# A change to a kernel

A Trainium2 kernel in raw Bass. Each change is traced through the code before it is run; then its result is given, and at the end why.

## The inputs

From the reference program:

~~~python
D_MODEL = 1024
BATCH = 1
SEQ = 256
DEPTH = 1
SB_HEADS = 8
SB_HEAD_DIM = 64
SB_WIDTH = SB_HEADS * SB_HEAD_DIM
SB_BLOCK = 128
POOL_WINDOWS = (2, 4, 8, 16)
POOL_GROUPS = 4
POOL_GROUP_DIM = 64
POOL_WIDTH = POOL_GROUPS * POOL_GROUP_DIM
GM_GROUPS = 4
GM_GROUP_DIM = 64
GM_WIDTH = GM_GROUPS * GM_GROUP_DIM
GM_CHUNK = 128
N_BRANCH = 3
D_FF = 4 * D_MODEL
RMS_EPS = 1e-6
IN_SIZES = (SB_WIDTH, SB_WIDTH, SB_WIDTH, POOL_WIDTH, GM_WIDTH, GM_WIDTH, N_BRANCH * D_MODEL)
D_IN = sum(IN_SIZES)
IN_SPLITS = tuple(int(s) for s in np.cumsum(IN_SIZES)[:-1])
DEPTH_2 = 2
N_MIXERS = 2
N_CONV_LAYERS = (DEPTH_2 + 1) // 2
N_ATTN_LAYERS = DEPTH_2 // 2
N_HEADS = 16
HEAD_DIM = D_MODEL // N_HEADS
MOBA_BLOCK = 256
MOBA_TOP_K = 3
Q_CHUNK = 64
CONV_WIDTH = 31
D_FF_2 = 4 * D_MODEL
N_MOD = 6
EPS = 1e-6
_drawn_inputs = setup_inputs
def setup_inputs(seed=0):
    out = dict(first_inputs(seed))
    for name, value in second_inputs(seed + 1).items():
        if name != "x":
            out[name + "_2"] = value
    return out
def setup_inputs(seed=0):
    import zlib
    import numpy as np
    out = dict(_drawn_inputs(seed))
    spreads = {}
    factors = {'gm_gain': 4.664,
     'b_spatial': 3.01,
     'mix_norm_g_2': 3.805,
     'conv_b_in_2': 8.0,
     'conv_dw_b_2': 8.0,
     'conv_ln_g_2': 4.692,
     'conv_ln_b_2': 8.0,
     'conv_b_out_2': 8.0,
     'attn_q_norm_g_2': 8.0,
     'attn_k_norm_g_2': 8.0}
    for name, (base, spread) in spreads.items():
        noise = np.random.default_rng([zlib.crc32(name.encode()), seed]).standard_normal(out[name].shape)
        drawn = base * np.exp(spread * noise) if base else spread * noise
        out[name] = __import__('jax').numpy.asarray(drawn.astype(out[name].dtype))
    for name, factor in factors.items():
        out[name] = (out[name] * factor).astype(out[name].dtype)
    return out
~~~

## The kernel

This version passes the check below. Parts that the changes do not touch are left out, as marked.

~~~python
from contextlib import ExitStack
import numpy as np
import concourse.bass as bass
from concourse import mybir
ALU = mybir.AluOpType
ACT = mybir.ActivationFunctionType
AX = mybir.AxisListType
F32 = mybir.dt.float32
F32R = mybir.dt.float32r
I32 = mybir.dt.int32
P = 128
SEQ = 256
TT = SEQ // P
D = 1024
KT = D // P
UNIT = 2048
RING = 4
EPS = 1e-6
RSQRT_MAGIC = 1597463007.0
HD = 64
SB_HEADS = 8
AT_HEADS = 16
TAPS = 31
PAD = TAPS - 1
SCALE = HD ** -0.5
# ... lines 26 to 33 left out
U_QKV, U_WO = 105, 117
# ... lines 35 to 71 left out
def build_kernel(nc, x, w_in, w_pool, pool_scale, gm_gain, w_spatial, b_spatial, w_br_sb, w_br_pool,
# ... lines 73 to 78 left out
    with ctx:
# ... lines 80 to 94 left out
        hi = place("hi", [P, RING, UNIT], F32R)
        lo = place("lo", [P, RING, UNIT], F32R)
        X = place("X", [P, TT, D])
        hTh = place("hTh", [P, KT, SEQ], F32R)
        hTl = place("hTl", [P, KT, SEQ], F32R)
# ... lines 100 to 104 left out
        stat = place("stat", [P, 352])
        zero_r = place("zero_r", [P, P], F32R)
        qk_gain = place("qk_gain", [P, 2])
# ... lines 108 to 159 left out
        Qs = big("Qs", 0, [P, TT, D])
        Ks = big("Ks", 8192, [P, TT, D])
        Vs = big("Vs", 16384, [P, TT, D])
        aS = hid_area("aS", 0, [P, 4, 2, 384])
        aT = big("aT", 24576, [P, 2, 2, 384])
        qT2 = ada_area("qT2", 0, [P, KT, SEQ])
        kT2 = ada_area("kT2", 8192, [P, KT, SEQ])
        ps = ctx.enter_context(nc.psum_tensor("ps", [P, 8, 512], F32))
        ident = cst[:, C_ID:C_ID + P]
# ... lines 169 to 173 left out
        dist = cst[:, C_DIST:C_DIST + 3 * P]
# ... lines 175 to 182 left out
        lo_made = sem("lo_made")
        used = sem("used")
# ... lines 185 to 224 left out
        hT_hi = sem("hT_hi")
        hT_lo = sem("hT_lo")
# ... lines 227 to 278 left out
        qk_kept = sem("qk_kept")
        qk_sq = sem("qk_sq")
        qk_ss = sem("qk_ss")
        qk_n = sem("qk_n")
        qk_tr = sem("qk_tr")
        qk_T = sem("qk_T")
        s_z = sem("s_z")
        s_arg = sem("s_arg")
        s_max = sem("s_max")
        s_exp = sem("s_exp")
        s_recip = sem("s_recip")
        s_p = sem("s_p")
        s_tr = sem("s_tr")
        s_pT = sem("s_pT")
        s_o = sem("s_o")
# ... lines 294 to 300 left out
        def split_lo(dve, n, slot, turn=False):
# ... lines 302 to 306 left out
        def act_step(act, u, j=None):
            act.wait_ge(used, u + 1)
            if not isinstance(u, int) or u + RING < N_UNITS:
                split_hi(act, u + RING, slot_of(u, j))
        def dve_step(dve, u, j=None, turn=False):
            if not isinstance(u, int) or u + RING < N_UNITS:
                split_lo(dve, u + RING, slot_of(u, j), turn)
        def slot_of(u, j):
            return (u if j is None else j) % RING
        def load(sp, n, src, j=None):
# ... lines 317 to 323 left out
        def unit_w(pe, u, j, act_h, act_l, k0, bank, first, nk=4):
            slot = slot_of(u, j)
            pe.wait_ge(lo_made, u + 1)
            wh = hi[:, slot].rearrange("p (k n) -> p k n", k=nk)
            wl = lo[:, slot].rearrange("p (k n) -> p k n", k=nk)
# ... lines 329 to 337 left out
        def unit_w_by_k(pe, units, k0, banks, fill, nk=4):
# ... lines 339 to 360 left out
        def unit_x_by_k(pe, u, k0, outs, fill):
            pe.wait_ge(lo_made, u + 1)
            wh = hi[:, slot_of(u, None)].rearrange("p (k n) -> p k n", k=4)
            wl = lo[:, slot_of(u, None)].rearrange("p (k n) -> p k n", k=4)
# ... lines 365 to 374 left out
        def mm(pe, o, lhs, rhs, start=False):
            return nc.tensor.matmul(o, lhs, rhs, start=start, stop=False, skip_group_check=True)
        def unit_x(pe, u, j, act_h, act_l, k0, outs, first, nk=4, cols=512, final=False, need=None, tail=None):
            slot = slot_of(u, j)
            pe.wait_ge(lo_made, u + 1)
            wh = hi[:, slot].rearrange("p (k n) -> p k n", k=nk)
            wl = lo[:, slot].rearrange("p (k n) -> p k n", k=nk)
            def products(o, tt, n, start, need=None):
                t = slice(tt * P, (tt + 1) * P)
                for k in range(nk):
                    if need is not None:
                        pe.wait_ge(hT_lo, need + k0 + k + 1)
                    mm(pe, o, act_h[:, k0 + k, t], wh[:, k, n], start and k == 0)
                    mm(pe, o, act_l[:, k0 + k, t], wh[:, k, n])
                    last = mm(pe, o, act_h[:, k0 + k, t], wl[:, k, n])
                return last
            if tail is not None:
                products(outs(0, 0), 0, slice(0, cols), first).then_inc(tile0_done, 1)
                products(outs(1, 0)[:, 0:SEQ], 1, slice(0, SEQ), first).then_inc(tile1_half, 1)
                products(ps[:, tail, 0:SEQ], 1, slice(SEQ, cols), True).then_inc(used, 1)
                return
            parts = UNIT // nk // cols
            for tt in range(TT):
                for c in range(parts):
                    last = products(outs(tt, c), tt, slice(c * cols, (c + 1) * cols), first,
                                    need if tt == 0 and c == 0 else None)
                if final and tt == 0:
                    last.then_inc(tile0_done, 1)
            last.then_inc(used, 1)
        def unit_by_tile(pe, u, k0):
            slot = slot_of(u, None)
            pe.wait_ge(lo_made, u + 1)
            wh = hi[:, slot].rearrange("p (k n) -> p k n", k=2)
            wl = lo[:, slot].rearrange("p (k n) -> p k n", k=2)
# ... lines 409 to 418 left out
        ROW_BANK = (3, 3, 3, 3, 3, 5)
        WARM_BANK = (2, 6, 2, 2, 5, 3)
        TAIL_BANK = (None, None, 6, 5, 3, 5)
# ... lines 422 to 435 left out
        def merged_act(act, fill, b):
            for k in range(KT):
                act.wait_ge(tr_done, 4 * fill + k // 2 + 1)
                nc.scalar.activation(hTh[:, k], tr_bank(k), ACT.Identity, bias=0.0,
                                     scale=1.0).then_inc(hT_hi, 1)
# ... lines 441 to 463 left out
        def hT_act(act, norm, bias=None):
# ... lines 465 to 467 left out
            for k in range(KT):
# ... lines 469 to 471 left out
                if bias is None:
                    ins = nc.scalar.activation(hTh[:, k], whole[:, k], ACT.Copy)
                else:
                    ins = nc.scalar.activation(hTh[:, k], whole[:, k], ACT.Identity, bias=bias(k))
# ... lines 476 to 480 left out
        def hT_dve(dve, norm, b, scale, bias=None):
            bank = ps[:, ROW_BANK[norm], 0:SEQ]
# ... lines 483 to 487 left out
            for kk in range(KT):
# ... lines 489 to 495 left out
                if bias is None:
                    ins = nc.vector.tensor_tensor(hTl[:, kk], whole[:, kk], hTh[:, kk].bitcast(F32),
                                                  ALU.subtract)
                else:
                    ins = nc.vector.scalar_tensor_tensor(out=hTl[:, kk], in0=whole[:, kk], scalar=bias(kk),
# ... lines 501 to 506 left out
        def link(dve, ins):
            links["dve"] += 1
            ins.then_inc(dve_chain, 1)
            dve.wait_ge(dve_chain, links["dve"])
# ... lines 511 to 540 left out
        def ss_col(post, c, tt=0, n=1):
            at = 4 * post + 2 * c + tt
            return stat[:, at:at + n]
        def rstd_col(post, tt=0, n=1):
            at = 8 + 2 * post + tt
            return stat[:, at:at + n]
        def first_col(post, tt, n=1):
            at = 32 + 2 * post + tt
            return stat[:, at:at + n]
        PART_SS = stat[:, 36:37]
# ... lines 551 to 574 left out
        def norm_act(act, norm, free, bias=None):
            def square_x(tt, c):
                nc.scalar.activation(junk_act[:, tt, c], halves(X, tt)[c], ACT.Square,
                                     scale=D ** -0.5, accum_out=ss_col(0, c, tt)).then_inc(ss_act, 1)
# ... lines 579 to 592 left out
            else:
# ... lines 594 to 603 left out
                nc.scalar.activation(junk_act[:, 1, 1, 0:SEQ], X[:, 1, 512:768], ACT.Square,
                                     scale=D ** -0.5, accum_out=PART_SS).then_inc(ss_act, 1)
# ... lines 606 to 614 left out
        def norm_dve(dve, norm, scale=None, between=lambda: None):
# ... lines 616 to 648 left out
        def stay_warm(n, bank=7, by=None):
            for _ in range(n):
                nc.tensor.matmul(ps[:, bank, 0:P], ident if by is None else by, ident if by is None else by,
                                 start=True, stop=True)
# ... lines 653 to 683 left out
        def y_bank(tt, c, base=0):
            return ps[:, base + 2 * tt + c]
# ... lines 686 to 695 left out
        def post_act(act, which, last):
            nc.scalar.preload_act_table_set(LN_EXP)
            for tt, c in QUARTERS:
# ... lines 699 to 701 left out
                nc.scalar.activation(junk_act[:, tt, c], y_bank(tt, c), ACT.Square,
                                     scale=D ** -0.5, accum_out=ss_col(1, c, tt)).then_inc(ss_post, 1)
# ... lines 704 to 731 left out
        def gated_dve(dve, which, last, row, scale=None, base=0, between=lambda: None):
# ... lines 733 to 759 left out
        def keep_row(act, layer, i):
            act.wait_ge(row_bc, 2 * layer + i + 1)
            nc.scalar.activation((row_a, row_b)[i][:], pair(6).rearrange("p b n -> p (b n)"),
                                 ACT.Copy).then_inc(row_kept, 1)
        def hid(t, c):
            return t[:, 4 * (c % 2):4 * (c % 2) + 4]
        def mlp_pe(pe, m):
# ... lines 767 to 774 left out
            def first(u, j, kept):
# ... lines 776 to 778 left out
            def second(par_, u, j, chunk, after=(None, None), final=False):
                pe.wait_ge(hid_lo, chunk)
                for h in range(2):
                    unit_x(pe, u + h, j + h, hid(hidh, par_), hid(hidl, par_), 0,
                           lambda tt, c, h=h: y_bank(tt, h), False, final=final and h == 1,
                           tail=TAIL_BANK[2 * m + 1] if final and h == 1 else None)
# ... lines 785 to 809 left out
        def mlp_act(act, m):
# ... lines 811 to 814 left out
            def hi_of(par_, chunk):
                act.wait_ge(sq_done, chunk + 1)
                nc.scalar.activation(hid(hidh, par_).rearrange("p k n -> p (k n)"), sqr[:],
                                     ACT.Copy).then_inc(hid_hi, 1)
            act_step(act, u0)
            act.wait_ge(used, u0 + 2)
# ... lines 821 to 823 left out
            def body(u, s, js, chunk):
                for j in js:
                    if j % 4 == 1 and j < len(js) - 1:
                        act.wait_ge(used, u + (j + 1))
# ... lines 828 to 846 left out
        ADA_MID = [(11, 0, 11), (12, 1, 6)]
# ... lines 848 to 856 left out
        def mid_load(pool, q, h):
            at = 2 * q + h
            _, layer, c = ADA_MID[q]
            pool.wait_ge(ada_step, STEPS_BEFORE_MID + 4 * at - (0 if at else 4))
            src = rows3(ada_w_2[layer])[:, 4 * h:4 * h + 4, c * 512:c * 512 + 512]
            pool.dma_start(ada_raw[:, 0], src).then_inc(mid_landed, 16)
        def ada_load(sp, chunk, h):
            number, layer, c = chunk
            sp.wait_ge(ada_step, number * 8 + (4 * h + 4))
            src = rows3(ada_w_2[layer])[:, 4 * h:4 * h + 4, bass.ds(c * 512, 512)]
            sp.dma_start(ada_raw[:, h], src).then_inc(ada_landed[h], 16)
# ... lines 868 to 881 left out
        def ada_half(dve, number, h, rows, acc):
            for k in range(4):
                step = number * 8 + (8 + 4 * h + k)
                w, s = rows[:, k], cond[:, 4 * h + k:4 * h + k + 1]
                if h == 0 and k == 0:
                    ins = nc.vector.tensor_scalar(acc[:], w, s, None, ALU.mult)
                else:
                    dve.wait_ge(ada_step, step)
                    ins = nc.vector.scalar_tensor_tensor(out=acc[:], in0=w, scalar=s, in1=acc[:],
                                                         op0=ALU.mult, op1=ALU.add)
                ins.then_inc(ada_step, 1)
# ... lines 893 to 895 left out
        def ada_keep(dve, chunk, bank=6):
# ... lines 897 to 899 left out
            nc.vector.tensor_tensor(modT[:, at], ps[:, bank, 0:4], ada_bT[:, at], ALU.add).then_inc(ada_kept, 1)
# ... lines 901 to 938 left out
        def mlp_sp(sp, m, w1, w2, ada_free):
            u0 = U_MLP[m]
            v1, v2 = rows3(w1), rows3(w2)
            def first(n, j, c, h):
# ... lines 943 to 952 left out
            for h in range(2):
                first(u0 + 2 + h, u0 + 2 + h, 1, h)
            for h in range(2):
                second(u0 + 4 + h, u0 + 4 + h, 0, h)
            with nc.sync.Fori(0, 3, 1) as i:
                n, s = 8 * i + (u0 + 6), u0 + 6
                for j in range(8):
                    c = 2 * i + (2, 1, 3, 2)[j // 2]
                    (first, second)[j // 2 % 2](n + j, s + j, c, j % 2)
# ... lines 962 to 967 left out
        qsq = big("qsq", 24576, [P, TT, 512])
        PAIRS = AT_HEADS // 2
        query_tiles = (slice(0, P), slice(P, 384))
        softmax_rows = [(i, c) for c in query_tiles for i in range(2)]
        def s_col(pair_, j, n):
            at = 320 + 16 * (pair_ % 2) + j
            return stat[:, at:at + n]
# ... lines 975 to 986 left out
        def taps_in(c):
            return taps_landed[c % 3], 16 * N_TAP_DMAS * (c // 3 + 1)
        def conv_lo(dve, k):
            dve.wait_ge(cs_y, k + 1)
            dve.wait_ge(hT_hi, 32 + k + 1)
            nc.vector.tensor_tensor(hTl[:, k], cxc[:, k], hTh[:, k].bitcast(F32),
                                    ALU.subtract).then_inc(hT_lo, 1)
        def chunk_bank(g):
# ... lines 995 to 1000 stand in the diff
            for name, src in which:
                at, n = PARAMS[name]
                if at < P:
                    v = src.rearrange("a (k p) -> (a k) p", p=P)
                    eng.dma_start(prow[at:at + n, 0], v).then_inc(landed, 16)
        def parameters_landed(eng):
            eng.wait_ge(par_in[0], 16 * 5)
            eng.wait_ge(par_in_pool, 16 * (N_PAR_DMAS[0] - 5))
        block = ctx.enter_context(nc.Block())
        @block.sync
        def _(sp):
            sp.dma_start(cst[:, 0:P], consts[:, 0:P]).then_inc(ident_in, 16)
            for tt in range(TT):
                sp.dma_start(X[:, tt], x[0, tt * P:(tt + 1) * P, :]).then_inc(x_in[tt], 16)
# ... lines 1015 to 1017 left out
            def misc_loads():
# ... lines 1019 to 1021 left out
                for g in range(4):
                    r = slice(HD * (g % 2), HD * (g % 2) + HD)
                    sp.dma_start(bsp[r, g // 2], b_spatial[0, g].partition_broadcast(HD)).then_inc(misc_in, 16)
                    sp.dma_start(wpd[r, g // 2, r], w_pool[0, g]).then_inc(misc_in, 16)
                for i, g in enumerate((attn_q_norm_g_2, attn_k_norm_g_2)):
                    for half in range(2):
                        sp.dma_start(qk_gain[HD * half:HD * half + HD, i:i + 1],
                                     g.rearrange("a d -> d a")).then_inc(qk_gain_in, 16)
            win = rows3(w_in[0])
            for c in range(4):
                for h in range(2):
# ... lines 1033 to 1043 left out
                    elif 2 * c + h >= 5:
# ... lines 1045 to 1109 left out
            for tt in range(TT):
                sp.wait_ge(x_ver, 2 * 5 + tt + 1)
                sp.dma_start(out[0, tt * P:(tt + 1) * P, :], X[:, tt]).then_inc(out_sem, 16)
            sp.wait_ge(out_sem, 32)
        @block.tensor
        def _(pe):
# ... lines 1116 to 1118 left out
            def first_parameters():
                parameters_landed(pe)
                nc.tensor.transpose(ps[:, 0, 0:N_MISC], prow[0:N_MISC, 0],
                                    ident[0:N_MISC, 0:N_MISC]).then_inc(par_tr, 1)
# ... lines 1123 to 1160 left out
            def suffix(h):
# ... lines 1162 to 1167 left out
                mm(pe, ps[:, 6, SEQ:384], tri, t[:, SEQ:384]).then_inc(sfx_done, 1)
            def values(h):
# ... lines 1170 to 1176 left out
                mm(pe, ps[r, 7, at + P:at + SEQ], vS[:, 1, v], a[:, SEQ:384]).then_inc(av_done, 1)
            for s in range(12):
                g = s // 2
                bank = chunk_bank(g)
# ... lines 1181 to 1226 left out
            def square(first, b, between):
                for c in range(2):
                    if c:
                        between()
                    for h in range(2):
# ... lines 1232 to 1234 left out
                        unit_x(pe, first + 2 * c + h, None, hTh, hTl, 4 * h,
                               lambda tt, _, c=c: y_bank(tt, c), h == 0, final=h == 1)
            def square_by_rows(first, b):
                for h in range(2):
                    for c in range(2):
                        unit_x(pe, first + 2 * h + c, None, hTh, hTl, 4 * h,
                               lambda tt, _, c=c: y_bank(tt, c), h == 0, need=8 * b if c == 0 else None,
                               tail=TAIL_BANK[2] if c == 1 and h == 1 else None)
# ... lines 1243 to 1251 left out
            def conv_in(c):
# ... lines 1253 to 1258 left out
                for h in range(2):
                    unit_w(pe, units[h], None, hTh, hTl, 0, chunk_bank(c) + h, True, nk=8)
            def conv(c):
                pe.wait_ge(*taps_in(c))
                for kk in range(2):
                    pe.wait_ge(sel_made, 2 * c + kk + 1)
                    for q in range(TAP_GROUPS):
                        for j in range(STRIPS):
                            last = mm(pe, ps[CH * j:CH * j + CH, 4 + c, kk * SEQ:(kk + 1) * SEQ],
                                      dw_sel[:, kk, q, j], taps4[:, c % 3, kk, j, 4 * q:4 * q + SEQ], q == 0)
                    last.then_inc(conv_pe, 1)
            def moments(c):
                for k in (2 * c, 2 * c + 1):
                    pe.wait_ge(cs_xc, k + 1)
                    mm(pe, ps[:, 4, 0:SEQ], ones, cacc[:, k], k == 0)
                for k in (2 * c, 2 * c + 1):
                    pe.wait_ge(cs_sq, k + 1)
                    last = mm(pe, ps[:, 4, SEQ:2 * SEQ], ones, cxc[:, k])
# ... lines 1277 to 1287 left out
            for k in range(2):
                last = mm(pe, ps[:, 4, 0:SEQ], ones, cacc[:, k], k == 0)
# ... lines 1290 to 1295 left out
            moments(1)
            pe.wait_ge(ada_kept, MID_FIRST + 2 + 1)
            conv(3)
            moments(2)
            moments(3).then_inc(cs_sum, 1)
            stay_warm(30)
            square_by_rows(U_COUT, 4)
            norm_pe(pe, 3)
# ... lines 1304 to 1387 stand in the diff
        def _(act):
            parameters_in(act, PAR_SRC[:5], par_in[0])
            nc.scalar.preload_act_table_set(LN_EXP)
            norm_act(act, 0, None)
            for n in range(2, RING):
                split_hi(act, n, n)
            act.wait_ge(par_ok, 1)
            nc.scalar.activation(cond[:, 8:16], par("c", 0, 8), ACT.Sigmoid).then_inc(cond_sig, 1)
            act_step(act, 0)
            act_step(act, 1)
            nc.scalar.activation(qT[:].rearrange("p k n -> p (k n)"),
                                 pair(0).rearrange("p b n -> p (b n)"), ACT.Copy).then_inc(qkv_kept, 1)
            for u in range(2, 8):
                act_step(act, u)
            act.wait_ge(ada_step, 8 + 8 * 2)
            nc.scalar.activation(vS[:], pair(4), ACT.Copy).then_inc(qkv_kept, 1)
            def gelu(x, dst):
                nc.scalar.activation(dst, x, ACT.Gelu_apprx_tanh).then_inc(gelu_done, 1)
            nc.scalar.preload_act_table_set(GELUS)
            act.wait_ge(pad_ok, 1)
            nc.scalar.activation(pp[:, :, 16:16 + SEQ], ps[:, 0].rearrange("p (k n) -> p k n", k=2),
                                 ACT.Copy).then_inc(p_kept, 1)
            gelu(ps[:, 1], gu[:].rearrange("p k n -> p (k n)"))
            act_step(act, 8)
            gelu(ps[:, 2], gv[:].rearrange("p t n -> p (t n)"))
            nc.scalar.preload_act_table_set("natural_log_exp_and_others")
            def softplus(h):
# ... lines 1415 to 1420 left out
                nc.scalar.activation(t, ps[:, 4 + h % 2, 0:384], ACT.Abs, scale=SCALE).then_inc(abs_done, 1)
                act.wait_ge(abs_done, h + 1)
                link_act(act, nc.scalar.activation(t, t, ACT.Exp, scale=-1.0))
                nc.scalar.activation(t, t, ACT.Ln, bias=1.0).then_inc(soft_done, 1)
            def o_split(k, bank, cols):
                nc.scalar.activation(hidh[:, k], ps[:, bank, cols], ACT.Copy).then_inc(o_hi, 1)
            for s in range(12):
                if s == 11:
                    act.wait_ge(used, U_GATE + 12)
                    nc.scalar.activation(gate[:, 5], pair(chunk_bank(5)), ACT.Copy).then_inc(gate_kept, 1)
                act_step(act, U_GATE + s)
                if s < SB_HEADS:
                    softplus(s)
                if 1 <= s < SB_HEADS + 1:
# ... lines 1435 to 1437 left out
                    nc.scalar.activation(a, a, ACT.Exp).then_inc(a_done, 1)
# ... lines 1439 to 1442 left out
                if s % 2 and s < 11:
                    g = s // 2
                    nc.scalar.activation(gate[:, g], pair(chunk_bank(g)), ACT.Copy).then_inc(gate_kept, 1)
            act.wait_ge(o_val, 1)
            for k in range(2):
                nc.scalar.activation(hidh[:, 6 + k], gt[:, 0, k * SEQ:(k + 1) * SEQ], ACT.Copy).then_inc(o_hi, 1)
            act.wait_ge(mix_done, 1)
            for k in range(2):
                nc.scalar.activation(hidh[:, 4 + k], ps[:, 5, k * SEQ:(k + 1) * SEQ], ACT.Copy,
                                     scale=par("pool_scale", k)).then_inc(o_hi, 1)
# ... lines 1453 to 1457 left out
            act.wait_ge(used, U_BR)
# ... lines 1459 to 1470 left out
            for c in range(4):
                act_step(act, U_CIN + 2 * c)
                act.wait_ge(used, U_CIN + 2 * c + 2)
                for i in range(2):
                    if c >= 2:
                        act.wait_ge(u_ok, 2 * (c - 2) + i + 1)
                    nc.scalar.activation(csg[:, c % 2, i], ps[:, chunk_bank(c) + 1, i * SEQ:(i + 1) * SEQ],
                                         ACT.Sigmoid, bias=par("conv_b_in", 8 + 2 * c + i)).then_inc(glu_sig, 1)
                act_step(act, U_CIN + 2 * c + 1)
                if c == 0:
                    keep_row(act, 0, 0)
                if c == 2:
                    act.wait_ge(conv_pe, 2)
                    for k in range(2):
                        nc.scalar.activation(cacc[:, k], ps[:, 4, k * SEQ:(k + 1) * SEQ], ACT.Identity,
                                             bias=par("conv_dw_b", k)).then_inc(conv_kept, 1)
            nc.scalar.preload_act_table_set(LN_EXP)
            act.wait_ge(first_sum, 1)
            nc.scalar.activation(cmean[:], ps[:, 4, 0:SEQ], ACT.Copy, scale=1.0 / SEQ).then_inc(first_mean, 1)
            for k in range(KT):
                act.wait_ge(cs_xc, k + 1)
                nc.scalar.activation(cxc[:, k], cacc[:, k], ACT.Square).then_inc(cs_sq, 1)
            act.wait_ge(cs_sum, 1)
            act.wait_ge(var_ok, 1)
            nc.scalar.activation(ctmp[:], ps[:, 4, 0:SEQ], ACT.Square, scale=1.0 / D).then_inc(shift_ok, 1)
            nc.scalar.activation(cshift[:], ps[:, 4, 0:SEQ], ACT.Copy, scale=1.0 / D).then_inc(shift_ok, 1)
            act.wait_ge(var_ok, 2)
            link_act(act, nc.scalar.activation(crstd[:], cvar[:], ACT.Ln))
            nc.scalar.activation(crstd[:], crstd[:], ACT.Exp, scale=-0.5).then_inc(ln_guess, 1)
            nc.scalar.preload_act_table_set(SILUS)
            for k in range(KT + 1):
                if k < KT:
                    act.wait_ge(cs_ln, k + 1)
                    nc.scalar.activation(cxc[:, k], cxc[:, k], ACT.Silu,
                                         bias=par("conv_ln_b", k)).then_inc(cs_y, 1)
                if k:
                    act.wait_ge(cs_y, k)
                    nc.scalar.activation(hTh[:, k - 1], cxc[:, k - 1], ACT.Copy).then_inc(hT_hi, 1)
            for u in range(U_COUT, U_COUT + 2):
                act_step(act, u)
            mod_norm(3, U_COUT + 4, 0, 3)
            mlp_act(act, 1)
            mod_norm(4, U_QKV, 1, 0)
            def keep_qkv(c, between=lambda: None):
# ... lines 1515 to 1559 stand in the diff
            mlp_act(act, 2)
        @block.vector
        def _(dve):
            nc.vector.sem_inc(ada_step, 8)
            nc.vector.sem_inc(ada_kept, 1)
            nc.vector.sem_inc(relu_done, 1)
            norm_dve(dve, 0)
            dve.wait_ge(par_tr, 1)
            nc.vector.tensor_copy(pcol[:, 0:N_MISC], ps[:, 0, 0:N_MISC]).then_inc(par_ok, 1)
# ... lines 1569 to 1575 left out
            for u in range(8):
                if u in (2, 3, 5, 6):
                    ada_unit(dve, *((0, 0), (0, 1), (), (1, 0), (1, 1))[u - 2])
                dve_step(dve, u)
# ... lines 1580 to 1588 left out
                if u == 3:
                    dve.wait_ge(used, 4)
                    nc.vector.tensor_copy(kT[:].rearrange("p k n -> p (k n)"),
                                          pair(2).rearrange("p b n -> p (b n)")).then_inc(kT_kept, 1)
            ada_keep(dve, ADA_IN[1])
            dve_step(dve, 8)
            def gating_norm():
                dve.wait_ge(gelu_done, 2)
                dve.wait_ge(misc_in, 16 * N_MISC_DMAS)
                for tt in range(TT):
                    link(dve, nc.vector.scalar_tensor_tensor(out=gv_sq[:], in0=gv[:, tt], scalar=1.0,
                                                             in1=gv[:, tt], op0=ALU.mult, op1=ALU.mult,
                                                             accum_out=stat[:, tt:tt + 1]))
# ... lines 1602 to 1626 left out
            for s in range(12):
                dve_step(dve, U_GATE + s)
                if 1 <= s < SB_HEADS + 1:
# ... lines 1630 to 1632 left out
                    nc.vector.tensor_tensor(t3, t3, ps[:, 6, 0:384], ALU.add).then_inc(arg_done, 1)
# ... lines 1634 to 1660 left out
            for c in range(2):
                dve.wait_ge(used, U_BR + c + 1)
# ... lines 1663 to 1666 left out
            dve.wait_ge(used, U_BR + 3)
            dve.wait_ge(gate_sig, 6)
            for c in range(2):
                g = gate[:, 2 + c]
                nc.vector.tensor_tensor(g, g, pair(4 + 2 * c), ALU.mult).then_inc(product_ok, 1)
            for c in range(2):
                for tt in range(TT):
                    dve.wait_ge(*((br_tile, 2 * c + tt + 1) if 2 * c + tt < 3 else (used, U_BR + 4)))
# ... lines 1675 to 1677 left out
                    nc.vector.tensor_tensor(gate[:, c, tt], gate[:, c, tt], g, ALU.add).then_inc(merged, 1)
# ... lines 1679 to 1745 left out
            nc.vector.tensor_scalar(cvar[:], ps[:, 4, SEQ:2 * SEQ], 1.0 / D, EPS, ALU.mult,
                                    ALU.add).then_inc(var_ok, 1)
# ... lines 1748 to 1758 left out
            link(dve, nc.vector.scalar_tensor_tensor(out=crstd[:], in0=ctmp[:], scalar=1.5, in1=crstd[:],
                                                     op0=ALU.add, op1=ALU.mult))
# ... lines 1761 to 1771 left out
            for h in range(2):
                ada_unit(dve, ADA_HEAD[1][0], h, skip(1))
                dve_step(dve, U_COUT + h, turn=h == 0)
            dve.wait_ge(pool_x, 1)
            dve.wait_ge(row_kept, 1)
            mod_scales(0, 3)
            gated_dve(dve, 2, U_COUT + 3, row_a, lambda k: mod_scale(0, 3, k),
                      between=lambda: ada_keep(dve, ADA_HEAD[1], 7))
            mod_hT(3, 5, 0, 3, U_COUT + 3)
            mlp_dve(dve, 1)
            mod_scales(1, 0)
# ... lines 1783 to 1796 stand in the diff
                    at = 32 * (c // 2)
                    cut = [slice(base + at, base + at + 32) for base in (128, 64, 256, 192)]
                    rsqrt(dve, *(stat[:, q] for q in cut), HD)
                    src = (Qs, Ks)[c // 2]
                    for cc in range(2):
                        for tt in range(TT):
                            v = src[:, tt, cc * 512:(cc + 1) * 512].rearrange("p (h d) -> p h d", d=HD)
                            m = 128 + at + 16 * cc + 8 * tt
# ... lines 1805 to 1837 stand in the diff
            dve.wait_ge(row_kept, 3)
            gated_dve(dve, 4, U_WO + 3, row_a, lambda k: mod_scale(1, 3, k), base=4)
            mod_hT(5, 8, 1, 3, U_WO + 3)
            mlp_dve(dve, 2)
            dve.wait_ge(row_kept, 4)
            gated_dve(dve, 5, U_MLP[2] + 31, row_b)
        @block.gpsimd
        def _(pool):
            nc.gpsimd.memset(zero_r[:].bitcast(F32), 0.0).then_inc(zero_ok, 1)
# ... lines 1847 to 1853 left out
            src = pp
            for g, w in enumerate(WINDOWS):
                dst, at = (pa, pb)[g % 2], w - 1
                link_pool(pool, nc.gpsimd.tensor_tensor(dst[:, :, at:], src[:, :, at:],
                                                        src[:, :, at - w // 2:16 + SEQ - w // 2], ALU.add))
                r = slice(HD * (g % 2), HD * (g % 2) + HD)
                link_pool(pool, nc.gpsimd.tensor_tensor(pool_mean[r, g // 2], dst[r, g // 2, 16:],
                                                        inv[r, g // 2], ALU.mult))
                src = dst
            nc.gpsimd.tensor_tensor(pp[:, :, 16:], pool_mean[:], pp[:, :, 16:],
                                    ALU.subtract).then_inc(pool_in, 1)
            for c in range(2):
                pool.wait_ge(product_ok, c + 1)
                nc.gpsimd.tensor_tensor(gate[:, c], gate[:, c], gate[:, 2 + c], ALU.add).then_inc(two_merged, 1)
# ... lines 1868 to 1899 left out
            for k in range(PAIRS):
                pool.wait_ge(s_recip, k + 1)
                for j, c in enumerate(query_tiles):
                    a = aS[:, k % 4, :, c]
                    y = s_col(k, 12 + 2 * j, 2).unsqueeze(2).broadcast_to([P, 2, c.stop - c.start])
                    nc.gpsimd.tensor_tensor(a, a, y, ALU.mult).then_inc(s_p, 1)
# ... lines 1906 to 1927 left out
~~~

## The check

Each version is built for the chip and then run in the instruction-level simulator with its race detector on. The run must end, and the outputs must be finite and agree with the reference within bounds. A version can fail by a data race, a semaphore race, a deadlock, NaN or inf, wrong values, a read of memory that it has not written, or a refusal by the build. The simulator fills memory that was never written with NaN and refuses most reads of bytes that still belong to an earlier tile.

## Change 1, to the kernel above

~~~diff
--- before.py
+++ after.py
@@ -995,6 +995,10 @@
             return 2 * (g % 2)
         def pair(bank):
             return ps[:, bank:bank + 2]
+        QKV_BANK = (0, 2, 0, 2, 4, 0)
+        QK_BANK = ((6, 7, 0, 1), (2, 3, 6, 7))
+        def value_bank(k):
+            return ((4, 6) if k < 4 else (0, 1))[k % 2]
         def row(v, n=D):
             return v.partition_broadcast(P)
         def parameters_in(eng, which, landed):
@@ -1304,84 +1308,109 @@
             mlp_pe(pe, 1)
             norm_pe(pe, 4)
             def qkv(c, between=lambda: None):
-                if c >= 2:
+                if 2 <= c < 4:
                     pe.wait_ge(qk_kept, c - 1)
                 for h in range(2):
                     if c == 0:
                         unit_x_by_k(pe, U_QKV + h, 4 * h, lambda tt: ps[:, tt], 6)
                         continue
                     unit_x(pe, U_QKV + 2 * c + h, None, hTh, hTl, 4 * h,
-                           lambda tt, _: ps[:, chunk_bank(c) + tt], h == 0)
+                           lambda tt, _: ps[:, QKV_BANK[c] + tt], h == 0)
                     if h == 0:
                         between()
-            def qk_transposes(src, first):
-                pe.wait_ge(qk_n, 1 + first // 4)
+            def unit_tile(u, tt, k0, o, first, need=None):
+                slot, t = slot_of(u, None), slice(tt * P, (tt + 1) * P)
+                pe.wait_ge(lo_made, u + 1)
+                wh = hi[:, slot].rearrange("p (k n) -> p k n", k=4)
+                wl = lo[:, slot].rearrange("p (k n) -> p k n", k=4)
+                for k in range(4):
+                    if need is not None:
+                        pe.wait_ge(hT_lo, need + k0 + k + 1)
+                    mm(pe, o, hTh[:, k0 + k, t], wh[:, k], first and k == 0)
+                    mm(pe, o, hTl[:, k0 + k, t], wh[:, k])
+                    last = mm(pe, o, hTh[:, k0 + k, t], wl[:, k])
+                if tt == TT - 1:
+                    last.then_inc(used, 1)
+            def qk_transposes(src, which):
+                pe.wait_ge(qk_n, which + 1)
                 for f in range(4):
-                    if first + f >= 2:
-                        pe.wait_ge(qk_T, first + f - 1)
                     for k in (2 * f, 2 * f + 1):
                         for tt in range(TT):
                             at = (k % 2) * SEQ + tt * P
-                            last = nc.tensor.transpose(ps[:, 6 + f % 2, at:at + P],
+                            last = nc.tensor.transpose(ps[:, QK_BANK[which][f], at:at + P],
                                                        src[:, tt, k * P:(k + 1) * P], ident)
                     last.then_inc(qk_tr, 1)
             def first_unit_done():
                 gate_row(pe, 1, 0)
+            def q_transposes():
+                pe.wait_ge(qk_kept, 3)
+                qk_transposes(Qs, 0)
             qkv(0)
             qkv(1, first_unit_done)
             pe.wait_ge(row_kept, 3)
             qkv(2)
             qkv(3)
-            qkv(4)
-            qk_transposes(Qs, 0)
-            qkv(5, lambda: qk_transposes(Ks, 4))
-            def out_unit(h, c):
-                unit_x(pe, U_WO + 2 * h + c, None, hTh, hTl, 4 * h,
-                       lambda tt, _: y_bank(tt, c, 4), h == 0, need=56 if c == 0 else None,
-                       tail=TAIL_BANK[4] if c == 1 and h == 1 else None)
-            for s in range(PAIRS + 4):
+            qkv(4, q_transposes)
+            pe.wait_ge(qk_kept, 4)
+            pe.wait_ge(qk_T, 2)
+            qk_transposes(Ks, 1)
+            pe.wait_ge(qk_T, 4)
+            def last_values(h, tt):
+                unit_tile(U_QKV + 10 + h, tt, 4 * h, ps[:, tt], h == 0)
+            def out_tile(c, tt):
+                unit_tile(U_WO + c, tt, 0, y_bank(tt, c, 4), True, need=56 if c == 0 and tt == 0 else None)
+            def pair_scores(s):
+                if s == 0:
+                    pe.wait_ge(qk_T, 8)
+                    pe.wait_ge(qk_kept, 5)
+                else:
+                    pe.wait_ge(s_arg, 2 * s)
+                for i in range(2):
+                    b, r = 5 + 2 * i, slice(HD * i, HD * i + HD)
+                    mm(pe, ps[:, b, 0:P], qT2[r, s, 0:P], kT2[r, s, 0:P], True)
+                    mm(pe, ps[:, b, P:384], qT2[r, s, P:SEQ], kT2[r, s, :]).then_inc(s_z, 1)
+            def pair_transposes(k):
+                pe.wait_ge(s_p, 2 * k + 2)
+                if k:
+                    pe.wait_ge(s_pT, k)
+                for i in range(2):
+                    for q in range(3):
+                        c = slice(q * P, (q + 1) * P)
+                        last = nc.tensor.transpose(ps[:, 2 + i, c], aS[:, k % 4, i, c], ident)
+                last.then_inc(s_tr, 1)
+            def pair_values(k):
+                pe.wait_ge(s_pT, k + 1)
+                if k % 4 >= 2:
+                    pe.wait_ge(hT_lo, 56 + k - 1)
+                elif k >= 4:
+                    pe.wait_ge(qk_kept, 6)
+                o = ps[:, value_bank(k)]
+                for i in range(2):
+                    r, v = slice(HD * i, HD * i + HD), slice((2 * k + i) * HD, (2 * k + i + 1) * HD)
+                    mm(pe, o[r, 0:SEQ], Vs[:, 0, v], aT[:, k % 2, i, 0:SEQ], True)
+                    last = mm(pe, o[r, P:SEQ], Vs[:, 1, v], aT[:, k % 2, i, SEQ:384])
+                last.then_inc(s_o, 1)
+            filler = {0: (0, 0), 1: (0, 1), 2: (1, 0), 4: (1, 1)}
+            for s in range(PAIRS + 3):
+                if s in filler:
+                    last_values(*filler[s])
                 if s < PAIRS:
-                    if s == 0:
-                        pe.wait_ge(qk_T, 8)
-                    if s >= 2:
-                        pe.wait_ge(s_arg, 2 * (s - 1))
-                    for i in range(2):
-                        b, r = 4 + 2 * (s % 2) + i, slice(HD * i, HD * i + HD)
-                        mm(pe, ps[:, b, 0:P], qT2[r, s, 0:P], kT2[r, s, 0:P], True)
-                        mm(pe, ps[:, b, P:384], qT2[r, s, P:SEQ], kT2[r, s, :]).then_inc(s_z, 1)
-                if s == 0:
-                    pe.wait_ge(qk_kept, 5)
-                if s < 2:
-                    stay_warm((8, 4)[s], bank=1)
-                if 3 <= s < PAIRS + 3:
-                    k = s - 3
-                    pe.wait_ge(s_p, 2 * k + 2)
-                    if k == 0:
-                        pe.wait_ge(qk_kept, 6)
-                    else:
-                        pe.wait_ge(s_pT, k)
-                    for i in range(2):
-                        for q in range(3):
-                            c = slice(q * P, (q + 1) * P)
-                            last = nc.tensor.transpose(ps[:, 2 + i, c], aS[:, k % 4, i, c], ident)
-                    last.then_inc(s_tr, 1)
-                if s >= 4:
-                    k = s - 4
-                    pe.wait_ge(s_pT, k + 1)
-                    if k >= 2:
-                        pe.wait_ge(hT_lo, 56 + k - 1)
-                    for i in range(2):
-                        r, v = slice(HD * i, HD * i + HD), slice((2 * k + i) * HD, (2 * k + i + 1) * HD)
-                        mm(pe, ps[r, k % 2, 0:SEQ], Vs[:, 0, v], aT[:, k % 2, i, 0:SEQ], True)
-                        last = mm(pe, ps[r, k % 2, P:SEQ], Vs[:, 1, v], aT[:, k % 2, i, SEQ:384])
-                    last.then_inc(s_o, 1)
-                if s == PAIRS + 1:
+                    pair_scores(s)
+                elif s == PAIRS:
+                    out_tile(0, 0)
+                elif s == PAIRS + 1:
+                    out_tile(0, 1)
+                else:
                     pe.wait_ge(s_arg, AT_HEADS)
-                    out_unit(0, 0)
-                if s == PAIRS + 2:
-                    out_unit(0, 1)
-            out_unit(1, 0)
-            out_unit(1, 1)
+                    out_tile(1, 0)
+                if 2 <= s < PAIRS + 2:
+                    pair_transposes(s - 2)
+                if s >= 3:
+                    pair_values(s - 3)
+            out_tile(1, 1)
+            for c in range(2):
+                unit_x(pe, U_WO + 2 + c, None, hTh, hTl, 4, lambda tt, _, c=c: y_bank(tt, c, 4), False,
+                       need=56 if c == 0 else None, tail=TAIL_BANK[4] if c == 1 else None)
             norm_pe(pe, 5)
             mlp_pe(pe, 2)
         @block.scalar
@@ -1515,45 +1544,57 @@
                 act_step(act, U_QKV + 2 * c)
                 between()
                 act_step(act, U_QKV + 2 * c + 1)
+                if c:
+                    act.wait_ge(qk_ss, c)
+                nc.scalar.activation(qsq[:], pair(QKV_BANK[c]), ACT.Square).then_inc(qk_sq, 1)
+                copy_qkv(c)
+            def copy_qkv(c):
                 dst = (Qs, Ks, Vs)[c // 2]
-                if c < 4:
-                    if c:
-                        act.wait_ge(qk_ss, c)
-                    nc.scalar.activation(qsq[:], pair(chunk_bank(c)), ACT.Square).then_inc(qk_sq, 1)
-                nc.scalar.activation(dst[:, :, (c % 2) * 512:(c % 2 + 1) * 512], pair(chunk_bank(c)),
+                nc.scalar.activation(dst[:, :, (c % 2) * 512:(c % 2 + 1) * 512], pair(QKV_BANK[c]),
                                      ACT.Copy).then_inc(qk_kept, 1)
-            def keep_T(dst, i, first):
+            def keep_T(dst, which):
                 for f in range(4):
-                    act.wait_ge(qk_tr, first + f + 1)
+                    act.wait_ge(qk_tr, 4 * which + f + 1)
                     nc.scalar.activation(dst[:, 2 * f:2 * f + 2].rearrange("p k n -> p (k n)"),
-                                         ps[:, 6 + f % 2], ACT.Copy,
-                                         scale=qk_gain[:, i:i + 1]).then_inc(qk_T, 1)
+                                         ps[:, QK_BANK[which][f]], ACT.Copy,
+                                         scale=qk_gain[:, which:which + 1]).then_inc(qk_T, 1)
+            def pair_exps(k):
+                act.wait_ge(s_max, k + 1)
+                for j, (i, c) in enumerate(softmax_rows):
+                    a = aS[:, k % 4, i, c]
+                    nc.scalar.activation(a, a, ACT.Exp, scale=SCALE, bias=s_col(k, 4 + j, 1),
+                                         accum_out=s_col(k, 8 + j, 1)).then_inc(s_exp, 1)
             keep_qkv(0)
             keep_qkv(1, lambda: keep_row(act, 1, 0))
             keep_qkv(2)
             keep_qkv(3)
             act.wait_ge(qk_gain_in, 64)
-            keep_qkv(4)
-            keep_T(qT2, 0, 0)
-            keep_qkv(5, lambda: keep_T(kT2, 1, 4))
-            for s in range(1, PAIRS + 5):
-                if s < PAIRS + 1:
-                    k = s - 1
-                    act.wait_ge(s_max, k + 1)
-                    for j, (i, c) in enumerate(softmax_rows):
-                        a = aS[:, k % 4, i, c]
-                        nc.scalar.activation(a, a, ACT.Exp, scale=SCALE, bias=s_col(k, 4 + j, 1),
-                                             accum_out=s_col(k, 8 + j, 1)).then_inc(s_exp, 1)
-                if 3 <= s < PAIRS + 3:
-                    k = s - 3
+            act_step(act, U_QKV + 8)
+            keep_T(qT2, 0)
+            act.wait_ge(used, U_QKV + 10)
+            copy_qkv(4)
+            keep_T(kT2, 1)
+            act_step(act, U_QKV + 9)
+            for s in range(PAIRS + 3):
+                if 2 <= s < PAIRS + 2:
+                    k = s - 2
                     act.wait_ge(s_tr, k + 1)
                     if k >= 2:
                         act.wait_ge(s_o, k - 1)
                     nc.scalar.activation(aT[:, k % 2], ps[:, 2:4, 0:384], ACT.Copy).then_inc(s_pT, 1)
-                if s >= 5:
-                    k = s - 5
+                if s == 4:
+                    act.wait_ge(used, U_QKV + 12)
+                    copy_qkv(5)
+                if s < PAIRS:
+                    pair_exps(s)
+                if s == 0:
+                    act_step(act, U_QKV + 10)
+                if s >= 3:
+                    k = s - 3
                     act.wait_ge(s_o, k + 1)
-                    nc.scalar.activation(hTh[:, k], ps[:, k % 2, 0:SEQ], ACT.Copy).then_inc(hT_hi, 1)
+                    nc.scalar.activation(hTh[:, k], ps[:, value_bank(k), 0:SEQ], ACT.Copy).then_inc(hT_hi, 1)
+                if s == 4:
+                    act_step(act, U_QKV + 11)
             for u in range(U_WO, U_WO + 2):
                 act_step(act, u)
             mod_norm(5, U_WO + 4, 1, 3)
@@ -1783,14 +1824,13 @@
             dve.wait_ge(row_kept, 2)
             gated_dve(dve, 3, U_MLP[1] + 31, row_b, lambda k: mod_scale(1, 0, k))
             mod_hT(4, 6, 1, 0, U_MLP[1] + 31)
-            for c in range(6):
+            for c in range(4):
                 for h in range(2):
                     dve_step(dve, U_QKV + 2 * c + h)
-                if c < 4:
-                    dve.wait_ge(qk_sq, c + 1)
-                    nc.vector.tensor_reduce(stat[:, 64 + 16 * c:80 + 16 * c].rearrange("p (t h) -> p t h", t=TT),
-                                            qsq[:].rearrange("p t (h d) -> p t h d", d=HD), AX.X,
-                                            ALU.add).then_inc(qk_ss, 1)
+                dve.wait_ge(qk_sq, c + 1)
+                nc.vector.tensor_reduce(stat[:, 64 + 16 * c:80 + 16 * c].rearrange("p (t h) -> p t h", t=TT),
+                                        qsq[:].rearrange("p t (h d) -> p t h d", d=HD), AX.X,
+                                        ALU.add).then_inc(qk_ss, 1)
                 if c in (1, 3):
                     dve.wait_ge(qk_ss, c + 1)
                     dve.wait_ge(qk_kept, c + 1)
@@ -1805,33 +1845,44 @@
                             y = stat[:, m:m + 8].unsqueeze(2).broadcast_to([P, 8, HD])
                             link(dve, nc.vector.tensor_tensor(v, v, y, ALU.mult))
                     dve_inc(qk_n)
-            for s in range(PAIRS + 5):
+            dve_step(dve, U_QKV + 8)
+            def pair_recip(k):
+                dve.wait_ge(s_exp, 4 * k + 4)
+                if k >= 2:
+                    dve.wait_ge(s_p, 2 * k - 2)
+                nc.vector.reciprocal(s_col(k, 12, 4), s_col(k, 8, 4)).then_inc(s_recip, 1)
+            def pair_arguments(s):
+                if s >= 4:
+                    dve.wait_ge(s_tr, s - 3)
+                for i in range(2):
+                    dve.wait_ge(s_z, 2 * s + i + 1)
+                    slope = float(np.float32(2.0 ** (-8.0 * (2 * s + i + 1) / AT_HEADS))) / SCALE
+                    nc.vector.scalar_tensor_tensor(out=aS[:, s % 4, i], in0=dist, scalar=slope,
+                                                   in1=ps[:, 5 + 2 * i, 0:384],
+                                                   op0=ALU.mult, op1=ALU.add).then_inc(s_arg, 1)
+                if s:
+                    pair_recip(s - 1)
+                dve.wait_ge(s_arg, 2 * s + 2)
+                for j, c in enumerate(query_tiles):
+                    link(dve, nc.vector.tensor_reduce(s_col(s, 2 * j, 2), aS[:, s % 4, :, c], AX.X, ALU.max))
+                nc.vector.tensor_scalar(s_col(s, 4, 4), s_col(s, 0, 4), -SCALE, None,
+                                        ALU.mult).then_inc(s_max, 1)
+            for s in range(PAIRS + 4):
                 if s < PAIRS:
-                    if s >= 4:
-                        dve.wait_ge(s_tr, s - 3)
-                    for i in range(2):
-                        dve.wait_ge(s_z, 2 * s + i + 1)
-                        slope = float(np.float32(2.0 ** (-8.0 * (2 * s + i + 1) / AT_HEADS))) / SCALE
-                        nc.vector.scalar_tensor_tensor(out=aS[:, s % 4, i], in0=dist, scalar=slope,
-                                                       in1=ps[:, 4 + 2 * (s % 2) + i, 0:384],
-                                                       op0=ALU.mult, op1=ALU.add).then_inc(s_arg, 1)
-                    dve.wait_ge(s_arg, 2 * s + 2)
-                    for j, c in enumerate(query_tiles):
-                        ins = nc.vector.tensor_reduce(s_col(s, 2 * j, 2), aS[:, s % 4, :, c], AX.X, ALU.max)
-                        link(dve, ins)
-                    nc.vector.tensor_scalar(s_col(s, 4, 4), s_col(s, 0, 4), -SCALE, None,
-                                            ALU.mult).then_inc(s_max, 1)
-                if 1 <= s < PAIRS + 1:
-                    k = s - 1
-                    dve.wait_ge(s_exp, 4 * k + 4)
-                    if k >= 2:
-                        dve.wait_ge(s_p, 2 * k - 2)
-                    nc.vector.reciprocal(s_col(k, 12, 4), s_col(k, 8, 4)).then_inc(s_recip, 1)
-                if s >= 5:
-                    k = s - 5
+                    pair_arguments(s)
+                elif s == PAIRS:
+                    pair_recip(s - 1)
+                if s == 1:
+                    dve_step(dve, U_QKV + 9)
+                if s >= 4:
+                    k = s - 4
                     dve.wait_ge(hT_hi, 56 + k + 1)
-                    nc.vector.tensor_tensor(hTl[:, k], ps[:, k % 2, 0:SEQ], hTh[:, k].bitcast(F32),
+                    nc.vector.tensor_tensor(hTl[:, k], ps[:, value_bank(k), 0:SEQ], hTh[:, k].bitcast(F32),
                                             ALU.subtract).then_inc(hT_lo, 1)
+                if s == 4:
+                    dve_step(dve, U_QKV + 10)
+                if s == PAIRS + 1:
+                    dve_step(dve, U_QKV + 11)
             for u in range(U_WO, U_WO + 2):
                 dve_step(dve, u, turn=u == U_WO)
             mod_scales(1, 3)
~~~

### Trace

1. Hunks in order.
 - Helpers: `QKV_BANK`, `QK_BANK`, `value_bank` name PSUM banks.
 - PE: chunk 4 moves to banks 4-5. Q transposes use banks 6,7,0,1 and K transposes 2,3,6,7. Chunk 5 (units 115, 116) is cut into `last_values` tiles at s=0,1,2,4. Scores use banks 5 and 7, values 4/6 then 0/1. The first output units become `out_tile` calls.
 - ACT: chunk copies split off, `keep_T` by `which`, `pair_exps`, pair loop one trip shorter at each stage, `act_step` moved in.
 - DVE: chunk loop cut to 4, `pair_recip` before the maxima, `dve_step` +9, +10, +11 inside the loop, `hTl` split at k = s-4.

2. Ring first, with U_QKV=105. Unit u needs `lo_made` ≥ u+1, which comes from `dve_step(u-4)`. Units 115 and 116 take it from +6 and +7, both in c=3. Unit 117 takes it from `dve_step(dve, U_QKV + 8)` before the pair loop, 118 from +9 at s=1, 119 from +10 at s=4, 120 from +11 at s=9. The matching `act_step` calls wait `used` 114, 115, 116 (met by filler s=1) and 117 (met by filler s=4). None of these needs a later trip of its own engine.

3. Is any bank of the Q/K stage still being read? Q transposes reach banks 0,1 after `pe.wait_ge(qk_kept, 3)`, so chunk 2 is copied. K transposes reach 2,3 after `qk_kept` 4 and 6,7 after `qk_T` 2. Chunk 4 in banks 4-5 follows qkv(0), which goes through `unit_x_by_k`, whose wait lines are left out. `last_values` writes banks 0,1 behind `pe.wait_ge(qk_T, 4)`. The printed waits close these.

4. Could ACT and PE lock at this stage? ACT waits `used` 114, then `qk_tr` 1..4. PE issues the Q transposes right after unit 113, before unit 114. ACT then waits `used` 115, and `copy_qkv(4)` gives `qk_kept` 5. K transposes need `qk_kept` 4 and `qk_n` 2, given by DVE c=3. At s=0 PE needs `qk_T` 8 and `qk_kept` 5, both coming. It advances.

5. Pair loop, trips 0 to 6. s=0: scores(0) go to banks 5,7 and DVE gives `s_arg` 2. s=1: scores(1) wait 2, so the single score buffer is safe. s=2: transposes(0) wait `s_p` 2. s=3: values(0) wait `s_pT` 1, given by ACT s=2. s=4: filler (1,1) gives `used` 117 before anything else, so ACT's `copy_qkv(5)` proceeds. s=5: values(2) wait `hT_lo` 57, given by DVE s=4 for k=0. s=6: values(3) wait 58, from DVE s=5. No cycle appears.

6. Is `hTh` overwritten while chunk 5 still reads it? Unit 115 reads columns 0-3 and ends at s=1; `hTh[:, 0]` is written only after `s_o` 1, from PE s=3. Unit 116 reads columns 4-7 and ends at s=4; `hTh[:, 4]` waits `s_o` 5, from PE s=7. The Trainium skill's TensorE page says matmuls start and complete in program order, so these increments cover the earlier reads.

7. Is `Vs` complete when read? k=0..3 use columns 0-511, behind `qk_kept` 5. k=4 and 5 wait `qk_kept` 6, which also frees banks 0,1. k=6 waits `hT_lo` 61 and k=7 waits 62, so banks 0,1 recycle safely. Likewise k=2 waits 57 for bank 4 and k=3 waits 58 for bank 6.

8. Who frees bank 4 before `out_tile(0, 0)`? Its output is `y_bank(0, 0, 4)` = bank 4, columns 0-511, and its first matmul starts a group there. The last values in bank 4 are k=2, since `value_bank(2)` is 4. DVE reads them in `hTl[:, k], ps[:, value_bank(k), 0:SEQ]` at DVE s=6, which raises `hT_lo` to 59. The tile waits `need + k0 + k + 1`, with need 56: 57 before k=0, 58 before k=1, 59 only before k=2. So six matmuls may write bank 4 on `hT_lo` 58 alone.

9. Does something PE waited on earlier order that DVE read anyway? PE's waits up to s=7:
 - scores(7) wait `s_arg` 14: DVE `pair_arguments(6)`, before the subtract in trip 6.
 - transposes(5) wait `s_p` 12: Pool after `s_recip` 6, which is `pair_recip(5)`, called inside `pair_arguments(6)`, again before the subtract.
 - transposes(5) and values(4) wait `s_pT` 5: ACT s=6, which waited `s_tr` 5 and `s_o` 3; the latest DVE increment behind it is `s_max` 6, from ACT s=5. That covers ACT's own read of k=2 at ACT s=5, not DVE's.
 - values(3) wait `hT_lo` 58, values(4) `qk_kept` 6, `lo_made` 118 dates from before the loop.
 The first signal after the subtract is `s_recip` 7 in DVE s=7. It reaches PE through `s_p` 14 in `pair_transposes(6)`, which stands after `out_tile(0, 0)` in the same trip s=8. So nothing orders the start in bank 4 after DVE's read of k=2.

10. The consequence: TensorE may write bank 4 while VectorE reads it, on the same bytes in all quadrants. The Trainium skill's PSUM page has no arbitration for this; it raises a collision error and readers mostly get wrong data. In the usual timing DVE's two maxima, one small scale and the subtract may finish first, while PE still awaits Pool, but no wait holds that order.

11. Remaining tiles. `out_tile(0, 1)` in bank 6 follows the `hT_lo` 60 wait at the end of tile (0,0), so k=3 is read. `out_tile(1, 0)` in bank 5 and (1,1) in bank 7 follow `pe.wait_ge(s_arg, AT_HEADS)`. Units 119 and 120 wait 61..64. The s_col rows, reused every second pair, are covered by `s_exp` and `s_max`. `aS` slots are covered by `s_tr`.

12. Forecast: counts and ring steps agree, and no lock was found. The one open edge is bank 4 between DVE's split of pair 2 and the first output tile at s=8, which waits one `hT_lo` step at a time where it needed 59 at its start. A race detector that follows orderings should report it; a detector that judges only overlap in time could let it by. A data race is the expected first failure.

Verdict before the run: it fails with a data race (chance of passing: 14 in 100).

### Result

The version failed with a data race.

~~~text
PsumBankConflict: PSUM bank conflict (core 0): PE WRITE(ps) and the earlier DVE READ(ps) both use PSUM bank 4, partitions 0-31, and nothing orders them: the earlier instruction is DVE instruction #752 and engine PE is only synchronized with DVE instructions through #748.
Prior Instruction I-8712 : DVE TensorTensor wait:S[hT_hi]>=59 out=[dt.float32r@hTl_54_set+512:[[2048, 128], [1, 256]]] in=[dt.float32@ps_set+2048:[[4096, 128], [1, 256]], dt.float32@hTh_53_set+512:[[2048, 128], [1, 256]]] op=AluOpType.subtract  update:S[hT_lo]++1
Current Instruction I-4845 :  PE Matmult wait:S[hT_lo]>=57 out=[dt.float32@ps_set+2048:[[4096, 128], [1, 512]]] in=[dt.float32r@hi_50_set+2048:[[8192, 128], [1, 512]], dt.float32r@hTh_53_set:[[2048, 128], [1, 128]]] start_tensor_calc=True stop_tensor_calc=False tile_size=(128, 128) tile_position=(0, 0) 
~~~

## Trying a fix

Steps 8 and 9 found it. DVE #752 is pair 2's subtract from bank 4, raising `hT_lo` to 59; PE's write is `out_tile(0, 0)` with its wait for 57. #748 fits `pair_recip(5)`, four instructions earlier. The tile's start must wait for 59.

~~~diff
--- before.py
+++ after.py
@@ -1398,4 +1398,5 @@
                     pair_scores(s)
                 elif s == PAIRS:
+                    pe.wait_ge(hT_lo, 59)
                     out_tile(0, 0)
                 elif s == PAIRS + 1:
~~~

The count 59 is raised by the very subtract that reads bank 4, and ACT's read of it comes before `hT_hi` 59, so both readers precede the tile. The tile already waits for 60 before its last product, so the earlier wait adds no lock. Banks 6, 5 and 7 are released by `hT_lo` 60 and `s_arg` 16. The remaining risk is a second fault in a left-out line, such as the ring's loads or a row's bank. Chance of passing: 82 in 100.

The patched version passed the check.

The run confirms the cure on this check; the patched version was not run on a chip. The added wait covers the subtract and gives up only the overlap of six matmuls with it; the rest of the change stays. "The tile's start must wait for 59" is too strong: `s_arg` 15, raised in DVE trip 7, would order the read as well, though later.

## Why change 1 failed

TensorE may write a bank anew only where its write is ordered after the last reads by other engines in the quadrants that it writes. Before the change the values used banks 0 and 1, and `out_unit(0, 0)` stood behind `s_arg` at `AT_HEADS`.

A chip is exposed if the write and the read overlap; the failing version was not run on one.

The trace in hindsight. Step 8 decided it, and step 9's conclusion holds.

Three statements are false.
- Step 1: "pair loop one trip shorter at each stage". On ACT the exponentials and the copy to `aT` move one trip earlier, but the copy to `hTh` moves two, from `k = s - 5` to `k = s - 3`.
- Step 9: "The first signal after the subtract is `s_recip` 7". The subtract itself raises `hT_lo` to 59, and trip 7 raises `s_arg` to 15 and 16 before `pair_recip(6)`. PE waits on none of these before the tile's first matmul.
- Step 11: "Units 119 and 120 wait 61..64". Only 119 carries those waits (`need=56 if c == 0 else None`); 120 follows it on PE.

The first result settles step 12's doubt whether the detector follows orderings: it objects that "nothing orders them". Step 3 rested partly on `unit_x_by_k`, of which the lines after the `lo_made` wait and the two views are left out. The patched version passed, so no second fault was hidden from this check.

To carry over. When a change gives PSUM banks a new rotation, find the last reader on another engine of each bank that TensorE writes anew, and check that a wait before the first of those writes covers that read, directly or through another engine; waits stepped per k for the input operand can reach it too late.
